# A change to a kernel

A Trainium2 kernel in raw Bass. Each change is traced through the code before it is run; then its result is given, and at the end why.

## The inputs

From the reference program:

~~~python
D_MODEL = 1024
BATCH = 1
SEQ = 256
DEPTH = 2
GRID_W = 64
CTX_LEN = 256
D_MIX = D_MODEL
CONF_W = D_MIX // 4
SCONV_W = D_MIX // 4
LRU_W = D_MIX // 2
MIX_HEAD_DIM = 64
MIX_HEADS = D_MIX // MIX_HEAD_DIM
CONF_K = 31
SCONV_K = 3
LRU_CONV_K = 4
CONF_PAD = ((CONF_K - 1) // 2, (CONF_K - 1) // 2)
SCONV_PAD = ((SCONV_K - 1) // 2, (SCONV_K - 1) // 2)
LRU_PAD = (LRU_CONV_K // 2, LRU_CONV_K - 1 - LRU_CONV_K // 2)
LRU_HEAD_DIM = 64
LRU_HEADS = LRU_W // LRU_HEAD_DIM
LRU_C = 8.0
D_FF = ((8 * D_MODEL // 3 + 127) // 128) * 128
N_EXPERTS = 8
TOP_K = 2
N_DENSE = (DEPTH + 1) // 2
N_MOE = DEPTH // 2
EPS = 1e-6
SPLITS = (CONF_W, 2 * CONF_W, 2 * CONF_W + SCONV_W, 2 * CONF_W + 2 * SCONV_W,
          2 * CONF_W + 3 * SCONV_W, 2 * CONF_W + 3 * SCONV_W + LRU_W)
W_IN_COLS = 2 * CONF_W + 3 * SCONV_W + 2 * LRU_W
C_X_START = SPLITS[4]
C_X_END = SPLITS[5]
kernel_name = 'hybrid_conformer_shortconv_rglru_moe_dit'
~~~

## The kernel

This version passes the check below. Parts that the changes do not touch are left out, as marked.

~~~python
import concourse.bass as bass
from concourse import mybir
from contextlib import ExitStack
F32 = mybir.dt.float32
F32R = mybir.dt.float32r
I32 = mybir.dt.int32
U32 = mybir.dt.uint32
ALU = mybir.AluOpType
ACT = mybir.ActivationFunctionType
AXX = mybir.AxisListType.X
P = 128
D = 1024
KD = D // P
NC = 256
NX = 256
T = NC + NX
GRID = 64
# ... lines 18 to 21 left out
NE = 8
CAP = 128
MORE = 3
NT = 4
NS = NE - NT
TURNS = NE + MORE + 1
# ... lines 28 to 39 left out
CW = 2048
RAW = 5
SPL = 3
WIN_ORDER = [0, 1, 4, 3, 2, 5, 6, 7, 8]
NWIN, NWOUT = 9, 4
UP, DOWN = 2 * KF // 2, KF // 2
PER_EXPERT = UP + DOWN
GROUPS = 4
# ... lines 48 to 52 left out
RING = 3
E_SLOT = [j % RING for j in range(PER_EXPERT)]
# ... lines 55 to 91 left out
TABLES, COLS = [], 0
# ... lines 93 to 140 left out
def program(nc, a, out, known, marks):
    def at(*name):
        return known[name] if known else 1
    ctx = ExitStack()
    with ctx:
        def sem(name):
            return ctx.enter_context(nc.semaphore(name))
        cursor = [-(-nc.sbuf_base // 64) * 64]
        def sb(name, shape, dt=F32):
            size = 4
            for s in shape[1:]:
                size *= s
            t = nc.alloc_sbuf_tensor_at(name, shape, dt, offset=cursor[0])
            cursor[0] += -(-size // 32) * 32
            return t
        ident = sb("ident", [P, P])
        ones_d = sb("ones_d", [P, 1])
        head_1 = sb("head_1", [P, HEADS - 2 + 32])
        eps = sb("eps", [P, 1])
# ... lines 160 to 163 left out
        modT = sb("modT", [P, 2, 48, 2])
# ... lines 165 to 169 left out
        xT = sb("xT", [P, KD, T])
        raw = sb("raw", [P, RAW, CW])
        w_hi = sb("w_hi", [P, SPL, CW], F32R)
        w_lo = sb("w_lo", [P, SPL, CW], F32R)
# ... lines 174 to 180 left out
        rs = sb("rs", [P, T])
# ... lines 182 to 204 left out
        hT = sb("hT", [P, KD, NX])
        ht_hi = sb("ht_hi", [P, 2, D], F32R)
        ht_lo = sb("ht_lo", [P, 2, D], F32R)
        selT = sb("selT", [P, NX], F32R)
# ... lines 209 to 212 left out
        hd_hi = sb("hd_hi", [P, KF, CAP], F32R)
        hd_lo = sb("hd_lo", [P, KF, CAP], F32R)
        y_hi = sb("y_hi", [P, D], F32R)
        y_lo = sb("y_lo", [P, D], F32R)
        rw = sb("rw", [P, KD, 32])
# ... lines 218 to 223 stand in the diff
        lg = sb("lg", [P, 2, NE])
        top = sb("top", [P, 2, 8])
        topi = sb("topi", [P, 2, 8], U32)
        topf = sb("topf", [P, 2, 8])
        pr = sb("pr", [P, 2, 4])
        oh = sb("oh", [P, 2, 2, NE])
        mask = sb("mask", [P, 2, NE])
        comb = sb("comb", [P, 2, TURNS])
        pos = sb("pos", [P, 2, TURNS])
        pos1 = sb("pos1", [P, 2, 1])
        cw1 = sb("cw1", [P, 2, 1])
        warm = sb("warm", [P, 1])
# ... lines 236 to 258 left out
        before = sb("before", [P, P])
# ... lines 260 to 271 left out
        y_s = sb("y_s", [P, 512])
        sel_x, sel, sel_s = picks[:, :, 0:P], picks[:, :, P:2 * P], picks[:, :, 2 * P:3 * P]
        JOINT = slice(P - XCAP, 2 * P + SCAP)
        JW = XCAP + CAP + SCAP
        def gather_width(s):
            return CAP + SCAP if s else CAP
        def gathered(n, s):
            w = gather_width(s)
# ... lines 280 to 287 stand in the diff
        early_in, table_in, gate_in, rout_in, stored = sem("early_in"), sem("table_in"), sem("gate_in"), sem("rout_in"), sem("stored")
        tokens_in = [sem(f"tokens_in{s}") for s in range(2)]
        raw_in = [sem(f"raw_in{s}") for s in range(RAW)]
        exp_in = [sem(f"exp_in{s}") for s in range(RAW)]
# ... lines 292 to 297 stand in the diff
            level[n % RAW] += 32 if c[0] == "up" else 16
            arrived[c] = level[n % RAW]
        e_arrived, e_level = [], [0] * RAW
        for j in range(PER_EXPERT):
            e_level[E_SLOT[j]] += 16
            e_arrived.append(e_level[E_SLOT[j]])
# ... lines 304 to 307 left out
        lo = [0, NC]
        streams = [(0, 1), (1,)]
        def tok(s):
            return slice(s * NC, (s + 1) * NC)
        def quarter(ts, g):
            n = (ts.stop - ts.start) // GROUPS
            return slice(ts.start + n * g, ts.start + n * g + n), slice(0, n)
# ... lines 315 to 317 left out
        def colv(name, i, n=1):
            return PT[:, COL[name] + i:COL[name] + i + n]
# ... lines 320 to 339 left out
        pe_n, act_n, dve_n, pool_n = (Count(marks) for _ in range(4))
        fpe_n, fact_n, fdve_n = (Count(marks) for _ in range(3))
        xpe_n, xact_n, xdve_n = (Count(marks) for _ in range(3))
        spe_n, sact_n, sdve_n = (Count(marks) for _ in range(3))
# ... lines 344 to 349 left out
        def mod_rows(l, q):
            b, half = {(0, 0): (4, 0), (0, 1): (5, 0), (0, 2): (4, 0), (0, 3): (4, 1), (0, 4): (5, 0), (0, 5): (5, 1),
# ... lines 352 to 372 left out
        def selTs(g=None):
            return xT[:, KD - 2 + g, 0:NC] if g is not None else xT[:, KD - 2:KD, 0:NC]
# ... lines 375 to 381 left out
        def _(sp):
# ... lines 383 to 397 left out
            def gate_weights(l):
                for w, name in enumerate(("lru_wa", "lru_wx")):
                    for d in range(2):
                        src = a[name][l, d].rearrange("(t u) i j -> u i t j", u=2)
                        for u in range(2):
                            half = slice(64 * u, 64 * u + 64)
# ... lines 404 to 418 left out
            def expert_chunk(e, j, slot, landed):
                if j < UP:
# ... lines 421 to 423 left out
                    sp.dma_start(slot.rearrange("p (k c) -> p k c", k=nk), src.rearrange("k p c -> p k c"))\
                      .then_inc(landed[E_SLOT[j]], 16)
                else:
                    src = a["moe_w2"][0].rearrange("e (k p) c -> (e k) p c", p=P)
                    src = src[bass.ds(e * KF + 2 * (j - UP), 2), :, :]
                    sp.dma_start(slot.rearrange("p (k c) -> p k c", k=2), src.rearrange("k p c -> p k c"))\
                      .then_inc(landed[E_SLOT[j]], 16)
            K = at("per_expert", "dve")
            last = {E_SLOT[j]: j for j in range(PER_EXPERT)}
            def taken(j, shift):
                if j < PER_EXPERT:
                    sp.wait_ge(dve_done, (at("first_lo", j) if shift is None else at("e_lo", j) + shift) if j >= SPL or
                               shift is None else at("next_lo", j) - K + shift)
                else:
                    sp.wait_ge(dve_done, at("next_lo", j - PER_EXPERT) + shift)
            def t_chunk(e, j):
                expert_chunk(e, j, raw[:, E_SLOT[j], :], exp_in)
            def s_chunk(e, j):
                expert_chunk(e, j, s_raw(j), s_in)
            def pair(e, e_s, after, after_s, n, top=False, last=False):
                for j in range(PER_EXPERT):
                    if not last or j + RING < PER_EXPERT:
# ... lines 446 to 452 stand in the diff
                        t_chunk(e if t < PER_EXPERT else after, t % PER_EXPERT)
            def expert_of(turn):
                return sp.value_load(order_i[0:1, bass.ds(turn, 1)], min_val=0, max_val=NE - 1)
            for c in CHUNKS[-RAW:]:
                sp.wait_ge(free_sem(c), at(*free_name(c)))
            sp.wait_ge(pe_done, at("mm", ORD[("w_out", 1, NWOUT - 1)]))
            sp.wait_ge(pool_done, at("rw_zero"))
            sp.dma_start(rw[:, :, 0:NE], a["router_w"][0].rearrange("(k p) e -> p k e", p=P)).then_inc(rout_in, 16)
            sp.dma_start(rb[0:NE, :], a["router_b"].rearrange("o e -> e o")).then_inc(rout_in, 16)
            sp.wait_ge(dve_done, at("order"))
            Ks = at("per_s", "pe")
            e = expert_of(0)
            for j in range(RING):
                t_chunk(e, j)
            sp.wait_ge(dve_done, at("order_s"))
            e_s = expert_of(NE)
            for j in range(RING):
                s_chunk(e_s, j)
            for j in range(AHEAD):
                taken(j, None)
                sp.wait_ge(x_pe, at("x_mm", j))
                t_chunk(e, j + RING)
            pair(e, e_s, expert_of(1), expert_of(NE + 1), 0, top=True)
# ... lines 476 to 495 stand in the diff
                if pool_n.n:
                    pool.wait_ge(pool_done, pool_n.n)
            for m, v in ((ident, 0.0), (ones_d, 1.0 / D), (eps, EPS)):
                own()
                nc.gpsimd.memset(m[:, :], v).then_inc(pool_done, pool_n())
            own()
            nc.gpsimd.affine_select(out=ident[:, :], in_=ident[:, :], compare_op=ALU.not_equal, fill=1.0, base=0,
                                    pattern=[[-1, P]], channel_multiplier=1).then_inc(pool_done, pool_n("ident"))
            own()
            nc.gpsimd.memset(cc[:, :, :], 0.0).then_inc(pool_done, pool_n("cc_zero"))
            for g in range(GROUPS):
                nc.gpsimd.tensor_copy(fold[:, 2 * g:2 * g + 2], ident[:, MOD_W * g:MOD_W * g + 2])\
                    .then_inc(pool_done, pool_n(*(("fold",) if g == GROUPS - 1 else ())))
# ... lines 509 to 585 left out
        def _(pe):
            def mm(dst, lhsT, rhs, first, last):
                return nc.tensor.matmul(dst, lhsT, rhs, start=first, stop=last)
# ... lines 589 to 592 left out
            def tables(n):
                _, rows, _ = TABLES[n]
# ... lines 595 to 628 left out
            def mean_square(l, w, ts, blocks):
                for d in blocks:
                    pe.wait_ge(act_done, at("sq", l, w, d))
                    for g in range(GROUPS):
                        tokens, cols = quarter(ts, g)
                        i = mm(STAT[32 * g:32 * g + 32, cols], ones_d[:, :].to_broadcast([P, 32]), sq[:, d % 2, tokens], d == 0, d == KD - 1)
                    i.then_inc(pe_done, pe_n("ms", l, w, d))
            def broadcast(dst, ts, done, count, *name):
                for g in range(GROUPS):
                    tokens, cols = quarter(ts, g)
                    i = mm(dst[:, tokens], ident[:, 32 * g:32 * g + 1].to_broadcast([P, P]), rs[:, cols], True, True)
                i.then_inc(done, count(*name))
# ... lines 641 to 696 left out
            def head_sums(l, ts, dst, blocks):
                for i8 in blocks:
                    pe.wait_ge(act_done, at("head_sq", l, i8))
                    for g in range(GROUPS):
                        tokens, cols = quarter(ts, g)
# ... lines 702 to 705 left out
            def head_factor(l, ts, i8):
                cols = head_cols(ts, i8 // 4)
                for g in range(GROUPS):
                    tokens, _ = quarter(ts, g)
# ... lines 710 to 714 left out
            for l in range(2):
# ... lines 716 to 733 left out
                for q in range(8):
# ... lines 735 to 751 left out
                    if q == 5:
                        head_sums(l, ts, HEAD_SUM[0], (2, 3))
                        pe.wait_ge(dve_done, at("conf_c", l, 1))
                        for v in range(2):
                            pe.wait_ge(act_done, at("conf_sq", l, v))
                            for g in range(GROUPS):
                                tokens, cols = quarter(ts, g)
# ... lines 759 to 858 left out
            Kd, Ka = at("per_expert", "dve"), at("per_expert", "act")
# ... lines 860 to 875 left out
            def back(blocks, done, count, name, x=False, s=False):
                def dst(d):
                    return bank[BACK[d // 2]][:, 256 * (d % 2):256 * (d % 2) + 256]
                for d in blocks:
                    mm(dst(d), y_hi[:, P * d:P * d + P], selT[:, :], True, False)
                    i = mm(dst(d), y_lo[:, P * d:P * d + P], selT[:, :], False, not (x or s))
                if x:
                    for d in blocks:
                        i = mm(dst(d), y_x[:, P * (d % 2):P * (d % 2) + P], selTx[:, d // 2, :], False, not s)
                if s:
                    for d in blocks:
                        i = mm(dst(d), y_s[:, P * (d % 4):P * (d % 4) + P], selTs(d // 4), False, True)
                i.then_inc(done, count(*name))
# ... lines 889 to 917 left out
            def turn_bank_free(j, de, ae, sd, sa, top, s):
# ... lines 919 to 922 left out
                _, kind, n = max(u for u in users if u[0] < j)
# ... lines 924 to 952 left out
            def s_mm(j, n, first):
# ... lines 954 to 974 left out
                else:
                    for kk in range(2):
                        k = 2 * (j - UP) + kk
                        u, place = s_place(k)
                        pe.wait_ge(s_act, at("s_hd", k // 8) + sa)
# ... lines 980 to 983 left out
                i.then_inc(s_pe, spe_n("s_mm", j))
            def expert(turn_no, top=False, s=True):
                de, ae = turn_no * Kd, turn_no * Ka
                sd, sa = (turn_no * Ksd, turn_no * Ksa) if s else (0, 0)
                first, second = top, isinstance(turn_no, int) and turn_no == 1
                def turn(p):
                    pe.wait_ge(dve_done, at("e_hid", p) + de)
                    for t in range(part_cols(p) // P):
                        i = nc.tensor.transpose(bank[TURN_BANK][:, P * t:P * t + P],
                                                hid[:, p % 2, P * t:P * t + P], ident[:, :])
                    i.then_inc(pe_done, pe_n("e_turn", p))
                def up(j):
                    m, k0, nk, c0, nc_ = UPC[j]
                    sl = j % SPL
                    if j in W1_FIRST[1:]:
                        pe.wait_ge(act_done, at("e_silu", 2 * W1_FIRST.index(j) - 1) + ae)
                    if j == W3_FIRST[0]:
# ... lines 1001 to 1007 stand in the diff
                    for kk in range(nk):
                        for o in range(0, nc_, 512):
                            n = min(512, nc_ - o)
                            at_ = nc_ * kk + o
                            i = split_mm(bank[2 * m + (c0 + o) // 512 % 2][:, 0:n],
                                         (hc_hi[:, k0 + kk, :], hc_lo[:, k0 + kk, :]),
                                         (w_hi[:, sl, at_:at_ + n], w_lo[:, sl, at_:at_ + n]),
# ... lines 1015 to 1017 left out
                    i.then_inc(pe_done, pe_n("e_mm", j))
                def down(j):
                    sl = j % SPL
                    if j == UP:
                        pe.wait_ge(dve_done, at("e_hid", PARTS - 1) + de)
                    pe.wait_ge(dve_done, at("e_lo", j) + de)
                    if (j - UP) % 2 == 0:
                        pe.wait_ge(dve_done, at("e_hd", (j - UP) // 2) + de)
                    for kk in range(2):
                        k = 2 * (j - UP) + kk
                        for half in range(2):
                            cols = slice(D * kk + 512 * half, D * kk + 512 * half + 512)
                            i = split_mm(bank[2 + half][:, :], (hd_hi[:, k, :], hd_lo[:, k, :]),
                                         (w_hi[:, sl, cols], w_lo[:, sl, cols]), k == 0, k == KF - 1)
                    i.then_inc(pe_done, pe_n("e_mm", j))
# ... lines 1033 to 1036 left out
                for j in range(PER_EXPERT):
# ... lines 1038 to 1051 left out
                    if j == SEL_AT:
                        pe.wait_ge(dve_done, at("e_add", 3) + de)
# ... lines 1054 to 1063 left out
                    for g in parts_at(S_TURN_AT, j) if s else ():
                        turn_bank_free(j, de, ae, sd, sa, top, s)
                        s_turn(g, sd)
                    for n in parts_at(X_TURN_AT, j) if top else ():
                        turn_bank_free(j, de, ae, sd, sa, top, s)
                        x_turn(n)
                    for n in GATHER_AT.get(j, ()):
                        if n == 0:
                            pe.wait_ge(dve_done, at("next_sel") + de)
                            if s:
                                pe.wait_ge(s_dve, at("s_sel") + sd)
                                pe.wait_ge(s_dve, at("s_hid", 2) + sd)
                        if n >= 3:
                            pe.wait_ge(act_done, at("next_hc", n - 3) + ae)
# ... lines 1078 to 1083 stand in the diff
            pe.wait_ge(act_done, at("ht_hi", 1, 1))
            first_gather(0, 4)
            pe.wait_ge(dve_done, at("ht_lo"))
            first_gather(1, 0)
            Ksd, Ksa = at("per_s", "dve"), at("per_s", "act")
            pe.wait_ge(x_dve, at("x_hc"))
# ... lines 1090 to 1093 left out
            n0, ns0 = pe_n.n, spe_n.n
            expert(0, top=True)
            marks[("per_expert", "pe")] = pe_n.n - n0
            marks[("per_s", "pe")] = spe_n.n - ns0
            pe_n.n, pe_n.again = n0, True
            spe_n.again = True
            expert(1)
            with pe.Fori(2, NT, 1) as e:
                expert(e)
            pe.wait_ge(s_dve, at("s_hc") + (NS - 1) * Ksd)
            pe.wait_ge(x_dve, at("again"))
            with pe.Fori(0, MORE, 1) as r:
                left = pe.value_load(again_i[0:1, 0, bass.ds(r, 1)], min_val=0, max_val=NE)
# ... lines 1107 to 1130 stand in the diff
                if s >= len(SPLIT):
                    return
                c = SPLIT[s]
                n = width(c)
                act.wait_ge(raw_in[POS[c] % RAW], arrived[c])
                if s >= SPL:
                    act.wait_ge(pe_done, at("mm", s - SPL))
                nc.scalar.activation(w_hi[:, s % SPL, 0:n], raw[:, POS[c] % RAW, 0:n], ACT.Copy)\
                    .then_inc(act_done, act_n("hi", s))
            def squares(l, w, ts, ready, blocks):
                for d in blocks:
                    act.wait_ge(dve_done, at("xT", *ready, d))
# ... lines 1143 to 1146 left out
            def root(l, w, ts):
                act.wait_ge(pe_done, at("ms", l, w, KD - 1))
                _, cols = quarter(ts, 0)
# ... lines 1150 to 1181 left out
            for l in range(2):
# ... lines 1183 to 1203 left out
                for c in WIN_ORDER[2:]:
# ... lines 1205 to 1208 left out
                    for t in range(2):
                        last = ("evac", s) if t else ()
# ... lines 1211 to 1232 left out
                def gates(d, t):
# ... lines 1234 to 1240 left out
                    nc.scalar.activation(lr[:, t, :], b[0][:, :], ACT.Tanh, scale=0.5,
                                         bias=colv("lru_ba", 8 * l + q)).then_inc(act_done, act_n())
                    nc.scalar.activation(li[:, t, :], b[1][:, :], ACT.Tanh, scale=0.5,
                                         bias=colv("lru_bx", 8 * l + q)).then_inc(act_done, act_n("gate_read", l, q))
                    act.wait_ge(act_done, act_n.n - 1)
                    k = 8 * l + q
                    nc.scalar.activation(la[:, t, :], lr[:, t, :], ACT.Exp, scale=cln[:, k:k + 1],
                                         bias=cln[:, k:k + 1]).then_inc(act_done, act_n())
                    nc.scalar.activation(lr[:, t, :], lr[:, t, :], ACT.Tanh, scale=clp[:, k:k + 1],
                                         bias=clp[:, k:k + 1]).then_inc(act_done, act_n())
# ... lines 1251 to 1257 left out
                def head_root(part):
                    act.wait_ge(pe_done, at("head_ms", l, (1, KD - 1)[part]))
                    _, cols = quarter(ts, 0)
# ... lines 1261 to 1267 left out
                for d in range(2):
# ... lines 1269 to 1274 left out
                    if d == 0:
# ... lines 1276 to 1281 left out
                        _, cols = quarter(ts, 0)
# ... lines 1283 to 1285 left out
                for t in range(2):
                    act.wait_ge(dve_done, at("conf_n", l, t))
                    nc.scalar.activation(y[:, t, ts], y[:, t, ts], ACT.Silu, scale=colv("conf_ln_g", 2 * l + t),
                                         bias=colv("conf_ln_b", 2 * l + t)).then_inc(act_done, act_n("conf_y", l, t))
# ... lines 1290 to 1342 left out
            Kp, Kd, Ka = (at("per_expert", x) for x in ("pe", "dve", "act"))
# ... lines 1344 to 1349 left out
            def x_step(j):
# ... lines 1351 to 1360 left out
                if j == X_Y_AT:
                    act.wait_ge(x_dve, at("x_slot_w"))
                    act.wait_ge(x_pe, at("x_mm", PER_EXPERT - 1))
                    nc.scalar.activation(y_x[:, :], bank[X_BANK][:, 0:256], ACT.Copy, scale=slot_wx[:, :])\
                        .then_inc(x_act, xact_n("x_y"))
            def s_step(j, n):
                sp_, sd = n * at("per_s", "pe"), n * at("per_s", "dve")
                for g in parts_at(S_SILU_AT, j):
                    w = 512 if g < 2 else 384
                    act.wait_ge(s_pe, at("s_mm", S_DONE_AT[g]) + sp_)
                    if g:
                        act.wait_ge(s_dve, at("s_hid", g - 1) + sd)
                    nc.scalar.activation(gs_s[:, 0:w], bank[4][:, 0:w], ACT.Silu).then_inc(s_act, sact_n("s_silu", g))
                for g in parts_at(S_TURN_AT, j - 1):
                    act.wait_ge(s_pe, at("s_turn", g) + sp_)
                    if g < 2:
                        nc.scalar.activation(hds(4 * g, 4), bank[TURN_BANK][:, :].rearrange("p (d c) -> p d c", d=2),
                                             ACT.Copy).then_inc(s_act, sact_n("s_hd", g))
                    else:
                        nc.scalar.activation(hds(8, 2), bank[TURN_BANK][:, 0:256].rearrange("p (d c) -> p d c", d=1),
                                             ACT.Copy).then_inc(s_act, sact_n())
                        nc.scalar.activation(hds(10), bank[TURN_BANK][:, 256:384], ACT.Copy)\
                            .then_inc(s_act, sact_n("s_hd", g))
                if j == PER_EXPERT - 1:
                    act.wait_ge(s_pe, at("s_mm", j) + sp_)
# ... lines 1386 to 1393 stand in the diff
                    n = part_cols(p) // P
                    act.wait_ge(pe_done, at("e_turn", p) + pp)
                    nc.scalar.activation(hd_hi[:, 4 * p:4 * p + n, :],
                                         bank[TURN_BANK][:, 0:n * P].rearrange("p (k c) -> p k c", c=CAP), ACT.Copy)\
                        .then_inc(act_done, act_n("e_hd_hi", p))
                for j in range(PER_EXPERT):
                    n = j + SPL
                    act.wait_ge(pe_done, at("e_mm", j) + pp)
                    if j == PER_EXPERT - 1:
                        act.wait_ge(dve_done, at("e_slot_w") + de)
                        for half in range(2):
                            nc.scalar.activation(y_hi[:, 512 * half:512 * half + 512], bank[2 + half][:, :], ACT.Copy,
# ... lines 1406 to 1414 stand in the diff
                            .then_inc(act_done, act_n("e_selT"))
                    for p in parts_at(TURN_AT, j - 1):
                        hd_high(p)
                    for p in parts_at(SILU_AT, j):
                        if p >= 2:
                            act.wait_ge(dve_done, at("e_hid", p - 2) + de)
                        nc.scalar.activation(gs[:, p % 2, 0:part_cols(p)], bank[p % 2][:, 0:part_cols(p)], ACT.Silu)\
                            .then_inc(act_done, act_n("e_silu", p))
                    if top:
                        x_step(j)
                    for n in GATHER_AT.get(j - 1, ()):
                        act.wait_ge(pe_done, at("next_gather", n) + pp)
                        k = 2 * (n % 4)
                        nc.scalar.activation((hc_hi, hc_lo)[n // 4][:, k:k + 2, :], gathered(n, s)[:, :, 0:CAP], ACT.Copy)\
                            .then_inc(act_done, act_n("next_hc", n))
                    if s:
                        s_step(j, turn_no)
            def first_gathered(part, b):
                for n in range(4):
                    act.wait_ge(pe_done, at("first_gather", part, n))
                    nc.scalar.activation((hc_hi, hc_lo)[part][:, 2 * n:2 * n + 2, :],
                                         bank[b + n][:, 0:2 * JW].rearrange("p (k c) -> p k c", k=2)[:, :, XCAP:XCAP + CAP],
                                         ACT.Copy).then_inc(act_done, act_n("first_hc", part, n))
# ... lines 1438 to 1440 left out
            for j in range(1, SPL):
                e_hi(j, 0, 0, "first_hi")
            n0, ns0 = act_n.n, sact_n.n
            expert(0, top=True)
            marks[("per_expert", "act")] = act_n.n - n0
# ... lines 1446 to 1453 stand in the diff
                with act.If(left > 0):
# ... lines 1455 to 1468 stand in the diff
            def own(back=0):
                dve.wait_ge(dve_done, dve_n.n - back)
            def low(s):
                if s >= len(SPLIT):
                    return
                n = width(SPLIT[s])
                dve.wait_ge(act_done, at("hi", s))
                V.tensor_tensor(w_lo[:, s % SPL, 0:n], raw[:, POS[SPLIT[s]] % RAW, 0:n],
                                w_hi[:, s % SPL, 0:n].bitcast(F32), ALU.subtract).then_inc(dve_done, dve_n("lo", s))
            def inverse_rms(l, w):
                ts = slice(lo[l] if w == 2 else 0, T)
                dve.wait_ge(act_done, at("sd", l, w))
                _, cols = quarter(ts, 0)
                V.reciprocal(rs[:, cols], rs[:, cols]).then_inc(dve_done, dve_n("r", l, w))
# ... lines 1483 to 1534 left out
            def to_columns(n):
                _, rows, col = TABLES[n]
# ... lines 1537 to 1541 left out
                V.tensor_copy(xT[:, d, :], bank[d % 6][:, :]).then_inc(dve_done, dve_n("xT", "in", d))
# ... lines 1543 to 1580 left out
            for l in range(2):
# ... lines 1582 to 1605 left out
                def gated(t):
# ... lines 1607 to 1611 left out
                    if l == 0:
                        last = NC // GRID - 1
# ... lines 1614 to 1618 left out
                def head_inverse(part):
                    cols = head_cols(ts, part)
# ... lines 1621 to 1636 left out
                conf_taps(budget["half"])
# ... lines 1638 to 1698 left out
                for d in range(2):
# ... lines 1700 to 1725 left out
                    for t in range(4):
# ... lines 1727 to 1729 left out
                        if d == 0:
                            V.tensor_tensor_scan(y[:, 4 + t, :], la[:, t, :], li[:, t, :], 0.0, ALU.mult, ALU.add)\
                                .then_inc(dve_done, dve_n("scan", l, 0, t))
                            if t == 2:
                                dve.wait_ge(act_done, at("conf_sd", l))
                                _, cols = quarter(ts, 0)
# ... lines 1736 to 1870 left out
            Kp, Ka, Kd = (at("per_expert", x) for x in ("pe", "act", "dve"))
# ... lines 1872 to 1881 left out
            def e_low(j, shift, high, name):
                dve.wait_ge(act_done, at(high, j) + shift)
                V.tensor_tensor(w_lo[:, j % SPL, :], raw[:, E_SLOT[j], :], w_hi[:, j % SPL, :].bitcast(F32),
                                ALU.subtract).then_inc(dve_done, dve_n(name, j))
            def add_back(d, done, level, count, name):
                dve.wait_ge(done, level)
                V.scalar_tensor_tensor(xT[:, d, NC:T],
                                       bank[BACK[d // 2]][:, 256 * (d % 2):256 * (d % 2) + 256],
                                       modT[:, 1, 40 + d, 1:2], xT[:, d, NC:T], ALU.mult, ALU.add)\
                    .then_inc(*count(name, d))
# ... lines 1892 to 1926 left out
            def full_experts():
# ... lines 1928 to 1941 left out
                V.tensor_scalar(order_t[:, NE:TURNS], iota_s[:, NE:TURNS], 0.0, None, ALU.add).then_inc(x_dve, xdve_n())
                x_own()
                V.tensor_copy(col_i[:, NT:NE], order_t[:, NE:TURNS]).then_inc(x_dve, xdve_n())
            def more_turns():
# ... lines 1946 to 1950 left out
                V.tensor_copy(order_i[:, NT:NE], order_t[:, 0:MORE + 1]).then_inc(x_dve, xdve_n("again"))
            def more_columns():
                x_own()
                for r in range(MORE + 1):
                    e = dve.value_load(order_i[0:1, NT + r:NT + r + 1], min_val=0, max_val=NE - 1)
                    for t in range(2):
# ... lines 1957 to 1964 stand in the diff
                    V.tensor_tensor(hd_lo[:, 4 * p:4 * p + n, :],
                                    bank[TURN_BANK][:, 0:n * P].rearrange("p (k c) -> p k c", c=CAP),
                                    hd_hi[:, 4 * p:4 * p + n, :].bitcast(F32), ALU.subtract)\
                        .then_inc(dve_done, dve_n("e_hd", p))
                for j in range(PER_EXPERT):
                    n = j + SPL
                    dve.wait_ge(pe_done, at("e_mm", j) + pp)
                    if j == PER_EXPERT - 1:
                        for half in range(2):
                            cols = slice(512 * half, 512 * half + 512)
                            dve.wait_ge(act_done, at("e_y_hi", half) + ae)
                            V.scalar_tensor_tensor(y_lo[:, cols], bank[2 + half][:, :], slot_w[:, :],
                                                   y_hi[:, cols].bitcast(F32), ALU.mult, ALU.subtract)\
                                .then_inc(dve_done, dve_n("e_y", half))
                    if 1 <= j <= KD // 2:
                        for d in ((2 * j + 2) % KD, (2 * j + 3) % KD):
                            if top:
                                V.memset(nil[:, d:d + 1], 0.0).then_inc(dve_done, dve_n("e_add", d))
# ... lines 1983 to 1985 left out
                    if j == SEL_AT + 1:
                        dve.wait_ge(dve_done, at("e_end") - Kd + de)
                        dve.wait_ge(act_done, at("e_selT") + ae)
                        V.tensor_copy(slot_w[:, :], bank[TURN_BANK][:, 256:257]).then_inc(dve_done, dve_n("e_slot_w"))
                    for p in parts_at(HID_AT, j):
                        w = part_cols(p)
                        dve.wait_ge(act_done, at("e_silu", p) + ae)
                        if p >= 2:
                            dve.wait_ge(pe_done, at("e_turn", p - 2) + pp)
                        V.tensor_tensor(hid[:, p % 2, 0:w], gs[:, p % 2, 0:w], bank[2 + p % 2][:, 0:w],
                                        ALU.mult).then_inc(dve_done, dve_n("e_hid", p))
                    if top:
                        x_step(j)
                    if s:
                        s_step(j, turn_no)
                    for p in parts_at(TURN_AT, j - 2):
# ... lines 2002 to 2009 stand in the diff
                        src = gathered(n, s)[:, :, CAP:CAP + SCAP]
                        if n < 4:
                            i = V.tensor_copy(dst, src)
                        else:
                            dve.wait_ge(s_dve, at("s_part", n - 4) + turn_no * at("per_s", "dve"))
                            i = V.tensor_tensor(dst, src, dst, ALU.add)
                        i.then_inc(s_dve, sdve_n(*(("s_part", n) if n < 7 else ("s_hc",))))
                    if top and j in MORE_AT:
                        (full_experts, more_turns, more_columns)[MORE_AT.index(j)]()
                    if j == PICK_AT:
                        pick(turn_no + 1, "next_sel", de)
                dve.wait_ge(dve_done, dve_n.n + de)
                V.memset(slot_w[:, :], 0.0).then_inc(dve_done, dve_n("e_end"))
            def s_pick(turn, shift, name):
                c = dve.value_load(col_i[0:1, bass.ds(turn, 1)], min_val=0, max_val=TURNS - 1)
                column = bass.ds(c, 1)
                V.tensor_copy(pos1_s[:, :, :], pos[:, :, column]).then_inc(s_dve, sdve_n())
                V.tensor_copy(cw1_s[:, :, :], comb[:, :, column]).then_inc(s_dve, sdve_n())
                dve.wait_ge(s_dve, sdve_n.n + shift)
                for t in range(2):
                    V.tensor_scalar(sel_s[:, t, :], iota_ss[:, :], pos1_s[:, t, :], None, ALU.is_equal)\
                        .then_inc(s_dve, sdve_n(*((name,) if t else ())))
# ... lines 2032 to 2036 left out
            for t in range(2):
                for half in range(2):
                    cols = slice(512 * half, 512 * half + 512)
# ... lines 2040 to 2055 left out
            e_low(0, 0, "first_hi", "first_lo")
            dve.wait_ge(x_dve, xdve_n.n)
            dve.wait_ge(s_dve, sdve_n.n)
            first_gathered(1, 0)
            for j in range(1, SPL):
                e_low(j, 0, "first_hi", "first_lo")
            n0, ns0 = dve_n.n, sdve_n.n
            expert(0, top=True)
            K = dve_n.n - n0
            marks[("per_expert", "dve")] = K
            marks[("per_s", "dve")] = sdve_n.n - ns0
# ... lines 2067 to 2074 stand in the diff
                left = dve.value_load(again_i[0:1, 0, bass.ds(r, 1)], min_val=0, max_val=NE)
# ... lines 2076 to 2098 stand in the diff
        "g_final"]
def build(nc, shapes, known):
    aps = {n: nc.dram_tensor(f"in_{n}", shape, F32, kind="ExternalInput").ap() for n, shape in shapes.items()}
    out = nc.dram_tensor("out_0", (1, NX, D), F32, kind="ExternalOutput").ap()
    marks = {}
    program(nc, aps, out, known, marks)
# ... lines 2105 to 2116 left out
~~~

## The check

Each version is built for the chip and then run in the instruction-level simulator with its race detector on. The run must end, and the outputs must be finite and agree with the reference within bounds. A version can fail by a data race, a semaphore race, a deadlock, NaN or inf, wrong values, a read of memory that it has not written, or a refusal by the build. The simulator fills memory that was never written with NaN and refuses most reads of bytes that still belong to an earlier tile.

## Change 1, to the kernel above

~~~diff
--- before.py
+++ after.py
@@ -218,6 +218,7 @@
         rb = sb("rb", [P, 1])
         fold_e = sb("fold_e", [P, NE])
         nil = sb("nil", [P, KD])
+        nil_a = sb("nil_a", [P, SPL])
         iota_ss = sb("iota_ss", [P, P])
         hidx = sb("hidx", [P, 256])
         iota_e = sb("iota_e", [P, NE])
@@ -280,8 +281,10 @@
             return bank[GATHER_BANK[n % 3]][:, 0:2 * w].rearrange("p (k c) -> p k c", k=2)
         cursor[0] = area
         fq = sb("fq", [P, KD, NX])
-        fy = sb("fy", [P, KD, NX])
         fo = sb("fo", [P, 2, D])
+        sums = sb("sums", [P, 4])
+        inv = sb("inv", [P, 2])
+        gain = raw[:, RING, 0:D]
         bank = [ctx.enter_context(nc.psum_tensor(f"bank{i}", [P, 512], F32)) for i in range(8)]
         MOD, STAT = bank[6], bank[7]
         pe_done, act_done, dve_done, pool_done = sem("pe_done"), sem("act_done"), sem("dve_done"), sem("pool_done")
@@ -292,6 +295,7 @@
         fin_dve, fin_act, fin_pe = sem("fin_dve"), sem("fin_act"), sem("fin_pe")
         x_dve, x_act, x_pe = sem("x_dve"), sem("x_act"), sem("x_pe")
         s_dve, s_act, s_pe = sem("s_dve"), sem("s_act"), sem("s_pe")
+        gain_in, m_act, m_dve = sem("gain_in"), sem("m_act"), sem("m_dve")
         s_in = [sem(f"s_in{s}") for s in range(RING)]
         arrived, level = {}, [0] * RAW
         for n, c in enumerate(CHUNKS):
@@ -446,7 +450,7 @@
                         sp.wait_ge(s_pe, at("s_mm", j) + n * Ks)
                         s_chunk(e_s if j + RING < PER_EXPERT else after_s, (j + RING) % PER_EXPERT)
                     t = j + RING + AHEAD
-                    if not last or t < PER_EXPERT + RING:
+                    if not last or t < PER_EXPERT:
                         taken(j + AHEAD, n * K)
                         if top and j + AHEAD < PER_EXPERT:
                             sp.wait_ge(x_pe, at("x_mm", j + AHEAD))
@@ -476,20 +480,26 @@
             with sp.Fori(1, NT - 1, 1) as n:
                 pair(expert_of(n), expert_of(n + NE), expert_of(n + 1), expert_of(n + NE + 1), n)
             sp.wait_ge(x_dve, at("again"))
-            pair(expert_of(NT - 1), expert_of(TURNS - 1), expert_of(NT), None, NT - 1, last=True)
+            pair(expert_of(NT - 1), expert_of(TURNS - 1), None, None, NT - 1, last=True)
+            sp.wait_ge(s_pe, at("s_mm", PER_EXPERT - 1) + (NT - 1) * Ks)
+            sp.dma_start(gain, a["g_final"].rearrange("(o c) -> o c", o=1).to_broadcast([P, D])).then_inc(gain_in, 16)
             with sp.Fori(0, MORE, 1) as r:
                 e = expert_of(NT + r)
-                after = expert_of(NT + 1 + r)
                 left = sp.value_load(again_i[0:1, 0, bass.ds(r, 1)], min_val=0, max_val=NE)
                 with sp.If(left > 0):
                     for j in range(PER_EXPERT):
-                        taken(j, (NT + r) * K)
-                        t = j + RING
-                        t_chunk(e if t < PER_EXPERT else after, t % PER_EXPERT)
+                        if j < RING:
+                            sp.wait_ge(dve_done, at("e_lo", PER_EXPERT - RING + j) - K + (NT + r) * K)
+                        elif j < RING + SPL:
+                            sp.wait_ge(m_dve, r * SPL + (j - RING + 1))
+                        else:
+                            sp.wait_ge(dve_done, at("e_lo", j - RING) + (NT + r) * K)
+                        t_chunk(e, j)
                 sp.nop()
-            sp.wait_ge(fin_dve, at("fin_out"))
-            sp.dma_start(out[0].rearrange("(t p) c -> p t c", p=P), fo[:, :, :]).then_inc(stored, 16)
-            sp.wait_ge(stored, 16)
+            for t in range(2):
+                sp.wait_ge(fin_dve, at("fin_out", t))
+                sp.dma_start(out[0][P * t:P * t + P, :], fo[:, t, :]).then_inc(stored, 16)
+            sp.wait_ge(stored, 32)
         @block.gpsimd
         def _(pool):
             def own():
@@ -1001,7 +1011,9 @@
                         pe.wait_ge(dve_done, at("e_add", KD - 1) + de)
                     elif j in W3_FIRST:
                         pe.wait_ge(dve_done, at("e_hid", 2 * W3_FIRST.index(j) - 1) + de)
-                    if j < SPL:
+                    if j < SPL and not s:
+                        pe.wait_ge(m_dve, (turn_no - NT) * SPL + (j + 1))
+                    elif j < SPL:
                         pe.wait_ge(dve_done, at("first_lo", j) if first else at("next_lo", j) - Kd + de)
                     else:
                         pe.wait_ge(dve_done, at("e_lo", j) + de)
@@ -1078,6 +1090,9 @@
                             if s:
                                 pe.wait_ge(s_dve, at("s_part", n - 3) + sd)
                         gather(n, s)
+                if not s:
+                    pe.wait_ge(dve_done, at("e_y", 1) + de)
+                    pe.wait_ge(act_done, at("next_hc", 7) + ae)
             pe.wait_ge(dve_done, at("first_sel"))
             pe.wait_ge(x_dve, at("x_sel"))
             pe.wait_ge(s_dve, at("s_first_sel"))
@@ -1107,24 +1122,22 @@
                 with pe.If(left > 0):
                     expert(r + NT, s=False)
                 pe.nop()
-            pe.wait_ge(fin_dve, at("last_y"))
+            pe.wait_ge(dve_done, at("e_y", 1) + (NT - 1) * Kd)
+            pe.wait_ge(act_done, at("next_hc", 7) + (NT - 1) * Ka)
+            for d in range(KD):
+                for n, y_part in enumerate((y_hi, y_lo)):
+                    mm(bank[d][:, 0:NX], y_part[:, P * d:P * d + P], selT[:, :], n == 0, False)
             pe.wait_ge(s_act, at("s_y") + (NS - 1) * Ksa)
-            for d in (0, 1, 4, 5):
-                back((d, d + 2), fin_pe, fpe_n, ("last_back", d), s=True)
             for d in range(KD):
-                pe.wait_ge(fin_dve, at("fin_sq", d))
-                for g in range(GROUPS):
-                    tokens, cols = quarter(slice(0, NX), g)
-                    i = mm(bank[7][32 * g:32 * g + 32, cols], ones_d[:, :].to_broadcast([P, 32]), fq[:, d, tokens], d == 0, d == KD - 1)
-            i.then_inc(fin_pe, fpe_n("fin_ms"))
-            pe.wait_ge(fin_dve, at("fin_r"))
-            broadcast(bank[7], slice(0, NX), fin_pe, fpe_n, "fin_rs")
-            for t in range(2):
-                for d in range(KD):
-                    pe.wait_ge(fin_dve, at("fin_y", d))
-                    i = nc.tensor.transpose(bank[2 * t + d // 4][:, P * (d % 4):P * (d % 4) + P],
-                                            fy[:, d, P * t:P * t + P], ident[:, :])
-                i.then_inc(fin_pe, fpe_n("fin_turn", t))
+                mm(bank[d][:, 0:NX], y_s[:, P * (d % 4):P * (d % 4) + P], selTs(d // 4), False, True)\
+                    .then_inc(fin_pe, fpe_n("last_back", d))
+            for half in range(2):
+                pe.wait_ge(fin_dve, at("last_add", 4 * half + 3))
+                for t in range(2):
+                    for d in range(4 * half, 4 * half + 4):
+                        i = nc.tensor.transpose(bank[2 * half + t][:, P * (d % 4):P * (d % 4) + P],
+                                                xT[:, d, NC + P * t:NC + P * t + P], ident[:, :])
+                    i.then_inc(fin_pe, fpe_n("fin_turn", t, half))
         @block.scalar
         def _(act):
             def hi(s):
@@ -1386,8 +1399,13 @@
                     act.wait_ge(s_dve, at("s_slot_w") + sd)
                     nc.scalar.activation(y_s[:, :], bank[4][:, :], ACT.Copy, scale=slot_ws[:, :])\
                         .then_inc(s_act, sact_n("s_y"))
-            def expert(turn_no, top=False, s=True):
+            def expert(turn_no, top=False, s=True, last=False):
                 pp, de = turn_no * Kp, turn_no * Kd
+                if not s:
+                    for j in range(SPL):
+                        act.wait_ge(exp_in[E_SLOT[j]], e_arrived[j] + turn_no * e_level[E_SLOT[j]])
+                        act.wait_ge(pe_done, at("e_mm", PER_EXPERT - SPL + j) - Kp + pp)
+                        nc.scalar.activation(w_hi[:, j, :], raw[:, E_SLOT[j], :], ACT.Copy).then_inc(m_act, 1)
                 act.wait_ge(act_done, at("table") - Ka + turn_no * Ka)
                 nc.scalar.activation(warm[:, :], eps[:, :], ACT.Silu).then_inc(act_done, act_n("table"))
                 def hd_high(p):
@@ -1406,9 +1424,12 @@
                                                  scale=slot_w[:, :]).then_inc(act_done, act_n("e_y_hi", half))
                     if n < PER_EXPERT:
                         e_hi(n, pp, turn_no * e_level[E_SLOT[n]], "e_hi")
-                    else:
+                    elif s and not last:
                         n -= PER_EXPERT
                         e_hi(n, pp, (turn_no + 1) * e_level[E_SLOT[n]], "next_hi")
+                    else:
+                        nc.scalar.activation(nil_a[:, j - PER_EXPERT + SPL:j - PER_EXPERT + SPL + 1], eps[:, :], ACT.Copy)\
+                            .then_inc(act_done, act_n("next_hi", n - PER_EXPERT))
                     if j == SEL_AT:
                         act.wait_ge(pe_done, at("e_turned") + pp)
                         nc.scalar.activation(selT[:, :], bank[TURN_BANK][:, 0:NX], ACT.Copy)\
@@ -1446,8 +1467,9 @@
             marks[("per_s", "act")] = sact_n.n - ns0
             act_n.n, act_n.again = n0, True
             sact_n.again = True
-            with act.Fori(1, NT, 1) as e:
+            with act.Fori(1, NT - 1, 1) as e:
                 expert(e)
+            expert(NT - 1, last=True)
             act.wait_ge(x_dve, at("again"))
             with act.Fori(0, MORE, 1) as r:
                 left = act.value_load(again_i[0:1, 0, bass.ds(r, 1)], min_val=0, max_val=NE)
@@ -1455,14 +1477,16 @@
                     expert(r + NT, s=False)
                 act.nop()
             nc.scalar.activation(idle[:, :], eps[:, :], ACT.Sqrt).then_inc(fin_act, fact_n())
-            act.wait_ge(fin_pe, at("fin_ms"))
-            _, cols = quarter(slice(0, NX), 0)
-            nc.scalar.activation(rs[:, cols], bank[7][:, cols], ACT.Sqrt, bias=eps[:, :])\
-                .then_inc(fin_act, fact_n("fin_sd"))
+            for half in range(2):
+                for t in range(2):
+                    act.wait_ge(fin_pe, at("fin_turn", t, half))
+                    k = 2 * t + half
+                    nc.scalar.activation(fq[:, 2 * k:2 * k + 2, :].rearrange("p k c -> p (k c)"), bank[2 * half + t][:, :],
+                                         ACT.Square, accum_out=sums[:, k:k + 1]).then_inc(fin_act, fact_n("fin_sq", t, half))
             for t in range(2):
-                act.wait_ge(fin_pe, at("fin_turn", t))
-                nc.scalar.activation(fo[:, t, 0:512], bank[2 * t][:, :], ACT.Copy)\
-                    .then_inc(fin_act, fact_n("fin_o", t))
+                act.wait_ge(fin_dve, at("fin_sum", t))
+                nc.scalar.activation(inv[:, t:t + 1], sums[:, 2 * t:2 * t + 1], ACT.Sqrt, bias=eps[:, :], scale=1.0 / D)\
+                    .then_inc(fin_act, fact_n("fin_sd", t))
         @block.vector
         def _(dve):
             V = nc.vector
@@ -1957,8 +1981,13 @@
                         V.tensor_tensor(pos[:, t, NE + r:NE + r + 1], pos[:, t, bass.ds(e, 1)], full[:, r:r + 1],
                                         ALU.subtract).then_inc(x_dve, xdve_n())
                     V.tensor_copy(comb[:, :, NE + r:NE + r + 1], comb[:, :, bass.ds(e, 1)]).then_inc(x_dve, xdve_n())
-            def expert(turn_no, top=False, s=True):
+            def expert(turn_no, top=False, s=True, last=False):
                 pp, ae, de = turn_no * Kp, turn_no * Ka, turn_no * Kd
+                if not s:
+                    for j in range(SPL):
+                        dve.wait_ge(m_act, (turn_no - NT) * SPL + (j + 1))
+                        V.tensor_tensor(w_lo[:, j, :], raw[:, E_SLOT[j], :], w_hi[:, j, :].bitcast(F32), ALU.subtract)\
+                            .then_inc(m_dve, 1)
                 def hd_low(p):
                     n = part_cols(p) // P
                     dve.wait_ge(act_done, at("e_hd_hi", p) + ae)
@@ -2002,8 +2031,11 @@
                         hd_low(p)
                     if n < PER_EXPERT:
                         e_low(n, ae, "e_hi", "e_lo")
+                    elif s and not last:
+                        e_low(n - PER_EXPERT, ae, "next_hi", "next_lo")
                     else:
-                        e_low(n - PER_EXPERT, ae, "next_hi", "next_lo")
+                        V.memset(nil[:, n - PER_EXPERT:n - PER_EXPERT + 1], 0.0)\
+                            .then_inc(dve_done, dve_n("next_lo", n - PER_EXPERT))
                     for n in GATHER_AT.get(j - 1, ()) if s else ():
                         dve.wait_ge(act_done, at("next_hc", n) + ae)
                         dst = hcs[:, 2 * (n % 4):2 * (n % 4) + 2, :]
@@ -2067,8 +2099,10 @@
             dve_n.n, dve_n.again = n0, True
             sdve_n.n, sdve_n.again = ns0, True
             x_own()
-            with dve.Fori(1, NT, 1) as e:
+            with dve.Fori(1, NT - 1, 1) as e:
                 expert(e)
+            dve_n.n, sdve_n.n = n0, ns0
+            expert(NT - 1, last=True)
             dve.wait_ge(dve_done, n0 + NT * K)
             dve_n.n = n0
             with dve.Fori(0, MORE, 1) as r:
@@ -2076,23 +2110,25 @@
                 with dve.If(left > 0):
                     expert(r + NT, s=False)
                 dve.nop()
-            V.memset(warm[:, :], 0.0).then_inc(fin_dve, fdve_n("last_y"))
             for d in range(KD):
-                add_back(d, fin_pe, at("last_back", d - d % 4 + 1), lambda *name: (fin_dve, fdve_n(*name)), "last_add")
+                dve.wait_ge(fin_pe, at("last_back", d))
+                V.scalar_tensor_tensor(xT[:, d, NC:T], bank[d][:, 0:NX], modT[:, 1, 40 + d, 1:2], xT[:, d, NC:T],
+                                       ALU.mult, ALU.add).then_inc(fin_dve, fdve_n("last_add", d))
+            for t in range(2):
+                for half in range(2):
+                    dve.wait_ge(fin_act, at("fin_sq", t, half))
+                V.tensor_tensor(sums[:, 2 * t:2 * t + 1], sums[:, 2 * t:2 * t + 1], sums[:, 2 * t + 1:2 * t + 2], ALU.add)\
+                    .then_inc(fin_dve, fdve_n("fin_sum", t))
+            dve.wait_ge(gain_in, 16)
+            for t in range(2):
+                dve.wait_ge(fin_act, at("fin_sd", t))
+                V.reciprocal(inv[:, t:t + 1], inv[:, t:t + 1]).then_inc(fin_dve, fdve_n())
                 dve.wait_ge(fin_dve, fdve_n.n)
-                V.tensor_tensor(fq[:, d, :], xT[:, d, NC:T], xT[:, d, NC:T], ALU.mult)\
-                    .then_inc(fin_dve, fdve_n("fin_sq", d))
-            dve.wait_ge(fin_act, at("fin_sd"))
-            _, cols = quarter(slice(0, NX), 0)
-            V.reciprocal(rs[:, cols], rs[:, cols]).then_inc(fin_dve, fdve_n("fin_r"))
-            dve.wait_ge(fin_pe, at("fin_rs"))
-            for d in range(KD):
-                V.scalar_tensor_tensor(fy[:, d, :], xT[:, d, NC:T], colv("g_final", d), bank[7][:, 0:NX],
-                                       ALU.mult, ALU.mult).then_inc(fin_dve, fdve_n("fin_y", d))
-            for t in range(2):
-                dve.wait_ge(fin_act, at("fin_o", t))
-                V.tensor_copy(fo[:, t, 512:D], bank[2 * t + 1][:, :])\
-                    .then_inc(fin_dve, fdve_n(*(("fin_out",) if t else ())))
+                for half in range(2):
+                    cols = slice(512 * half, 512 * half + 512)
+                    V.scalar_tensor_tensor(fo[:, t, cols], bank[2 * half + t][:, :], inv[:, t:t + 1], gain[:, cols],
+                                           ALU.mult, ALU.mult)\
+                        .then_inc(fin_dve, fdve_n(*(("fin_out", t) if half else ())))
 _INS = ["x", "c", "ctx", "c_ctx", "w_mod", "b_mod", "g_norm1", "g_norm2", "w_in", "conf_w", "conf_b", "conf_ln_g",
         "conf_ln_b", "sconv_w", "lru_conv_w", "lru_conv_b", "lru_wa", "lru_ba", "lru_wx", "lru_bx", "lru_lam",
         "g_mix", "w_out", "ffn_w1", "ffn_w3", "ffn_w2", "router_w", "router_b", "moe_w1", "moe_w3", "moe_w2",
~~~

### Trace

1. Hunks in order.
- `nil_a`: [P, 3] fp32, 32 bytes after `nil`.
- `fy` goes; `sums`, `inv` and the alias `gain = raw[:, RING, 0:D]` (raw slot 3) come, and `fo` moves down.
- New semaphores `gain_in`, `m_act`, `m_dve`.
- SP: the last `pair` stops at `t < PER_EXPERT`; the gain DMA is added; the MORE loop loads all chunks of its own expert; two stores.
- PE: MORE turns wait on `m_dve` for j < SPL and have two end waits. The tail uses bank[0..7] for the back product, then transposes into banks 0..3.
- ACT: a prologue for `not s`, `last=True` placeholders, turn NT-1 unrolled, Square with `accum_out`, Sqrt on [P, 1].
- DVE: the matching prologue and placeholders, turn NT-1 unrolled, a new tail.

2. Chunk count. D_FF = 2816, so KF = 22, UP = 22, DOWN = 11, PER_EXPERT = 33, and 33 % 3 = 0. Slots of chunks 30, 31, 32 are 0, 1, 2. Per slot `e_level` is 11*16 = 176. Turn 3's first RING+AHEAD chunks come from the pair for turn 2; the last pair issues t up to 32. Four turns then give 704 per slot, and `after=None` is never used. In MORE, r = 0, chunk 0 brings 720, which equals ACT's `e_arrived[0] + 4*176`. The counts agree.

3. Can a MORE load overwrite a slot still read? For j = 0..2 SP waits `at("e_lo", 30 + j) - K + (NT + r) * K`, the previous turn's last use of slot j. `e_low` itself waits for the ACT read of the chunk. For j = 3..5 it waits `m_dve` at r*3 + 1..3, the new low part of chunks 0..2. For j = 6..32 it waits `e_lo` of 3..29 in the current turn. Every chunk waits for the slot's previous reader, so this closes.

4. Can the prologue deadlock or race? ACT for j = 0 waits on exp_in and on `e_mm(30)` of the previous turn, then writes `w_hi[:, 0]` and raises `m_act`. PE's `e_mm(30)` itself waited on `e_lo(30)`, so DVE's old read of w_hi is finished. DVE waits `m_act >= (turn_no - NT)*3 + j + 1`, writes w_lo, raises `m_dve`; PE waits for the same number. At r = 0 the values are 1, 2, 3; at r = 1 they are 4, 5, 6. Each semaphore has one incrementing engine. SP's chunk 3 needs `m_dve` 1, which needs only chunk 0. No cycle.

5. Do the placeholders keep the counts? In `last` or `not s` turns ACT writes `nil_a` columns 0..2 (j = 30..32) with one `act_done` each, and DVE memsets `nil` columns 0..2 with one `dve_done` each. The replaced `e_hi`/`e_low` gave one each. PE for turn 3 waits `next_lo - Kd + 3*Kd`, which are turn 2's real loads, as the loop 1..NT-2 still does them. Turn 4 waits `m_dve` instead.

6. Is nil_a rewritten unordered? Turn 4 writes it at j = 30; by then ACT has waited on `e_turn`, which needs `e_hid`, which needs `e_silu` of turn 4, a later act_done count than turn 3's nil_a. For `nil`, each DVE expert ends with `dve.wait_ge(dve_done, dve_n.n + de)`. Nothing reads either.

7. Unrolled turn 3. DVE uses `dve_n.n + de` at its end, so a counter left at n0 + K would wait for too much. The line `dve_n.n, sdve_n.n = n0, ns0` resets it: n0 + K + 3K minus the final increment. The printed ACT expert lines use no absolute counter, so the missing reset there matters only for lines left out; ACT's MORE expert also followed the traced loop without one. `pick(4)` with an integer index reads `col_i` entry 4, written by `full_experts` in turn 0.

8. Does PE enter turn 4 too early now that the `next_lo` wait is gone? Before the MORE loop PE waits `s_hc + (NS-1)*Ksd`, and DVE reaches that only after `next_hc` 7. `m_dve` also follows DVE's `n0 + NT * K`. Between MORE turns the new end waits on `e_y` 1 and `next_hc` 7 serve. Closed.

9. Gain. SP waits for the last `s_mm` of turn 3, then writes raw slot 3. The s chunks are recycled on exactly that semaphore, so PE is their reader as far as printed lines show; MORE writes slots 0..2 only. DVE waits `gain_in` 16 before reading. The source is row-broadcast over 128 partitions, 4 KiB each; the Trainium skill permits a repeated source in one DMA. Its 1-D shape is not printed.

10. PSUM before the final back product. All eight banks are overwritten. `e_y` 1 closes banks 2 and 3 and all earlier DVE e-reads; `next_hc` 7 and `s_hc` close the gather banks; `s_y` closes bank 4 and, through `s_slot_w`, the s reads up to it. If MORE ran, the end waits cover the last turn inside the If. Each bank has one group: start at y_hi, then y_lo, then y_s with stop. The Trainium skill's page on PSUM says a first matmul clears the has_written bits of its bank, and no other group shares it.

11. Transposes. Half 0 waits `last_add` 3, and DVE has read banks 0..3; it writes banks 0 and 1. Half 1 waits `last_add` 7 and writes 2 and 3. DVE meanwhile reads 4..7, and ACT reads 0, 1 while PE writes 2, 3. Banks never coincide. Tile (half, t) holds tokens 128t.. and features 512*half.., so `bank[2*half+t]` matches both ACT and DVE readers.

12. Normalisation. k = 2t + half: sums for token block t are columns 2t and 2t+1, added after both `fin_sq` waits. Sqrt takes scale 1/D and bias eps, giving the root of mean square plus eps. DVE waits `fin_sd`, inverts, waits for itself (`fdve_n.n`), then multiplies by `inv` as a [P, 1] scalar and by gain. One PSUM input, as the PSUM page requires. ACT's Square reads all precede `fin_sd`, so there is no ACT/DVE bank meeting.

13. Aliasing. `area` is set in lines left out. fq, fo, sums and inv fill less of it than before. All of them are first written after `fin_turn` or later, behind every PE read; ACT's and DVE's own moe work is behind the waits in steps 8 and 10. xT's selTs columns 0:NC do not meet the NC:T update. The 32-byte shift from nil_a touches no printed capacity figure.

14. Stores. `("fin_out", t)` is named at half 1; SP stores block t while DVE writes the other block. The total 32 is waited.

15. No fault found. The riskiest new access is the MORE prologue's write of w_hi/w_lo, closed by ACT's wait on `e_mm(PER_EXPERT - SPL + j) - Kp + pp`. Remaining doubt lies in the unseen `area` and `Count` lines. The forecast is a pass.

Verdict before the run: it passes the check (chance of passing: 82 in 100).

### Result

The version failed with a data race.

~~~text
PsumBankConflict: PSUM bank conflict (core 0): PE WRITE(bank4) and the earlier Activation READ(bank4) both use PSUM bank 4, partitions 0-31, and nothing orders them: the earlier instruction is Activation instruction #684 and engine PE is only synchronized with Activation instructions through #682.
Prior Instruction I-12020 : ACT Activation wait:S[s_dve]>=67 out=[dt.float32@y_s_154_set:[[512, 128], [1, 512]]] in=[dt.float32@bank4_set:[[512, 128], [1, 512]], 0, dt.float32@slot_ws_138_set:[[1, 128], [1, 1]], 0] func=ActivationFunctionType.Copy  update:S[s_act]++1
Current Instruction I-10291 :  PE Matmult out=[dt.float32@bank4_set:[[512, 128], [1, 256]]] in=[dt.float32r@selT_93_set:[[256, 128], [1, 256]], dt.float32r@y_hi_100_set+512:[[1024, 128], [1, 128]]] start_tensor_calc=True stop_tensor_calc=False tile_size=(128, 128) tile_position=(0, 0) 
~~~

## Trying a fix

The message names a PE write of bank 4 and ACT instruction #684, an earlier read of it into `y_s`, with PE synchronized only through #682. That read is the `s_y` copy in `s_step`, which follows the gather copies in ACT's last expert step. The changed tail waits for `next_hc` 7, then sends `y_hi` and `y_lo` into `bank[d]` for all d. At d = 4 it starts a group in bank 4, while the wait for `s_y` stands after the loop. Step 10 named the right guard but placed it too early. The new `bank[d]` loop set this off. A repair can put that wait before the first write of bank 4. At d == 4 it also precedes banks 5 to 7 and every `y_s` product, and leaves banks 0 to 3 as they are.

~~~diff
--- before.py
+++ after.py
@@ -1126,7 +1126,8 @@
             pe.wait_ge(act_done, at("next_hc", 7) + (NT - 1) * Ka)
             for d in range(KD):
+                if d == 4:
+                    pe.wait_ge(s_act, at("s_y") + (NS - 1) * Ksa)
                 for n, y_part in enumerate((y_hi, y_lo)):
                     mm(bank[d][:, 0:NX], y_part[:, P * d:P * d + P], selT[:, :], n == 0, False)
-            pe.wait_ge(s_act, at("s_y") + (NS - 1) * Ksa)
             for d in range(KD):
                 mm(bank[d][:, 0:NX], y_s[:, P * (d % 4):P * (d % 4) + P], selTs(d // 4), False, True)\
~~~

The same semaphore level now stands ahead of the first matmul into bank 4, so the `s_y` read has ended before that write. No count changes, and `s_y` needs only the last `s_mm` and `s_slot_w`, neither of which waits for this tail, so no deadlock follows. The run stopped here, so banks 5 to 7 and the new normalisation remain untested; a fault there, or in the left-out `area`, is the main risk. Chance of passing: 83 in 100.

The patched version passed the check.

The pass confirms that `s_y` before bank 4 removes the fault, and that the banks and normalisation behind it meet the bounds; the patched version was not run on a chip. The patch cures it. Banks 5 to 7 now wait for `s_y` too, while banks 0 to 3 do not; whether banks 5 to 7 need that wait rests on lines left out. The try's "needs only" left out that `s_y` also follows ACT's earlier instructions. That neither these nor `s_slot_w` wait for the tail rests partly on lines left out, but the run ended without a deadlock.

## Why change 1 failed

The deciding rule comes from the PSUM page: two engines on one bank and quadrant need an order, so the wait on a bank's last reader has to precede the first write. The earlier kernel's tail waited for `s_y` before its own calls of `back`.

On a chip, an overlap raises `PSUM_COLLISION` and gives wrong reads. Without one, the overwrite could still come before the read (not run).

The trace in hindsight. Step 10 went wrong. It closed bank 4 with "`s_y` closes bank 4", although the diff prints that wait after the first `for d in range(KD)` loop. Setting the wait's place against `bank[4]` in that loop, and against ACT's `nc.scalar.activation(y_s[:, :], bank[4][:, :], ...)`, would have shown it before the run.

Its list of waits was meant to cover all eight banks. For bank 4 neither wait that stands directly before the overwrite, `e_y` 1 or `next_hc` 7, follows the `s_y` read. Its words "through `s_slot_w`, the s reads" lean on the same late wait.

Step 15 named the MORE prologue as the riskiest access; the matmuls brought ahead of the `s_y` wait were riskier. The prologue's lines are unchanged in the patched version, which passed; whether that run entered a MORE turn is not printed.

To carry over. When a change lets PE write a PSUM bank earlier, check for each bank and quadrant that PE is ordered after the last access of every other engine before its first write there, not merely before a later matmul whose SBUF operand such a reader produces.
